# A change to a kernel

A Trainium2 kernel in Tile for eight cores. Each change is traced through the code before it is run; then its result is given, and at the end why.

## The inputs

From the reference program:

~~~python
D_MODEL = 1024
BATCH = 1
SEQ = 256
DEPTH = 2
GRID_W = 64
CTX_LEN = 256
QBLK = 128
EPS = 1e-6
NEG_INF = -1e30
ROPE_DIM = 64
ROPE_BASE = 10000.0
N_MOD = 9
FFN_DIM = 2816
FFN_RES = 0.5
N_BRANCH = 3
DIFF_D = 64
DIFF_HEADS = D_MODEL // (2 * DIFF_D)
DIFF_V = 2 * DIFF_D
WIN_HEAD_DIM = 64
WIN_Q_HEADS = D_MODEL // WIN_HEAD_DIM
WIN_KV_HEADS = WIN_Q_HEADS // 4
WIN_GROUP = WIN_Q_HEADS // WIN_KV_HEADS
WINDOW = 128
WIN_SCALE = WIN_HEAD_DIM ** -0.5
MLA_HEADS = D_MODEL // 128
MLA_Q_RANK = 384
MLA_KV_RANK = 256
MLA_NOPE = 128
MLA_ROPE = ROPE_DIM
MLA_V = 128
MLA_SCALE = (MLA_NOPE + MLA_ROPE) ** -0.5
MIX_SPLITS = (
    DIFF_HEADS * 2 * DIFF_D,
    DIFF_HEADS * 2 * DIFF_D,
    DIFF_HEADS * DIFF_V,
    WIN_Q_HEADS * WIN_HEAD_DIM,
    WIN_KV_HEADS * WIN_HEAD_DIM,
    WIN_KV_HEADS * WIN_HEAD_DIM,
    MLA_Q_RANK,
    MLA_KV_RANK,
    MLA_ROPE,
    N_BRANCH * D_MODEL,
)
MIX_IN = sum(MIX_SPLITS)
_drawn_inputs = setup_float32
def setup_float32(seed: int = 0) -> dict:
    key = jax.random.key(0)
    ks = jax.random.split(key, 19)
    nrm = lambda k, shape, scale: scale * jax.random.normal(k, shape, jnp.float32)
    return {
        'x': nrm(ks[0], (BATCH, SEQ, D_MODEL), 1.0),
        'c': nrm(ks[1], (BATCH, D_MODEL), 1.0),
        'ctx': nrm(ks[2], (BATCH, CTX_LEN, D_MODEL), 1.0),
        'c_ctx': nrm(ks[3], (D_MODEL,), 1.0),
        'ada_w': nrm(ks[4], (DEPTH, D_MODEL, N_MOD * D_MODEL), 0.3 * D_MODEL ** -0.5),
        'ada_b': nrm(ks[5], (DEPTH, N_MOD * D_MODEL), 0.02),
        'norm_g': 1.0 + nrm(ks[6], (DEPTH, 6, D_MODEL), 0.02),
        'ffn_w_in': nrm(ks[7], (DEPTH, 2, D_MODEL, 2 * FFN_DIM), D_MODEL ** -0.5),
        'ffn_w_out': nrm(ks[8], (DEPTH, 2, FFN_DIM, D_MODEL), FFN_DIM ** -0.5),
        'mix_w_in': nrm(ks[9], (DEPTH, D_MODEL, MIX_IN), D_MODEL ** -0.5),
        'diff_lambda': nrm(ks[10], (DEPTH, 4, DIFF_D), 0.1),
        'diff_subln_g': 1.0 + nrm(ks[11], (DEPTH, DIFF_V), 0.02),
        'win_sink': nrm(ks[12], (DEPTH, WIN_Q_HEADS), 0.5),
        'mla_q_norm_g': 1.0 + nrm(ks[13], (DEPTH, MLA_Q_RANK), 0.02),
        'mla_kv_norm_g': 1.0 + nrm(ks[14], (DEPTH, MLA_KV_RANK), 0.02),
        'mla_w_uq': nrm(ks[15], (DEPTH, MLA_Q_RANK, MLA_HEADS * (MLA_NOPE + MLA_ROPE)), MLA_Q_RANK ** -0.5),
        'mla_w_ukv': nrm(ks[16], (DEPTH, MLA_KV_RANK, MLA_HEADS * (MLA_NOPE + MLA_V)), MLA_KV_RANK ** -0.5),
        'branch_w': nrm(ks[17], (DEPTH, N_BRANCH, D_MODEL, D_MODEL), D_MODEL ** -0.5),
        'mix_w_out': nrm(ks[18], (DEPTH, D_MODEL, D_MODEL), D_MODEL ** -0.5),
    }
def setup_float32(seed=0):
    import zlib
    import numpy as np
    out = dict(_drawn_inputs(seed))
    spreads = {}
    factors = {'norm_g': 5.389,
     'diff_lambda': 5.383,
     'diff_subln_g': 8.0,
     'win_sink': 8.0,
     'mla_q_norm_g': 8.0,
     'mla_kv_norm_g': 8.0}
    for name, (base, spread) in spreads.items():
        noise = np.random.default_rng([zlib.crc32(name.encode()), seed]).standard_normal(out[name].shape)
        drawn = base * np.exp(spread * noise) if base else spread * noise
        out[name] = jnp.asarray(drawn.astype(out[name].dtype))
    for name, factor in factors.items():
        out[name] = (out[name] * factor).astype(out[name].dtype)
    return out
def setup_inputs():
    return {k: jnp.asarray(v).astype(jnp.bfloat16) for k, v in setup_float32(0).items()}
~~~

## The kernel

This version passes the check below. Parts that the changes do not touch are left out, as marked.

~~~python
import math
import numpy as np
import concourse.bass as bass
from concourse import mybir
BF = mybir.dt.bfloat16
F16 = mybir.dt.float16
F32 = mybir.dt.float32
AF = mybir.ActivationFunctionType
ALU = mybir.AluOpType
AX = mybir.AxisListType
ALL = ("core_a", "core_b", "hbm")
NCORE = 8
G8 = [list(range(8))]
D = 1024
KB = 8
EPS = 1e-6
FF = 352
MT = [(0, 128), (128, 128), (256, 96)]
def input_shard_spec():
    return {
        "x": (None, ALL, None),
        "ctx": (None, ALL, None),
        "mla_w_uq": (None, None, ALL),
        "mla_w_ukv": (None, None, ALL),
        "branch_w": (None, None, None, ALL),
    }
# ... lines 27 to 46 left out
SWAP = [i ^ 16 for i in range(32)]
def kernel(tc, ins, outs):
    nc = tc.nc
    from contextlib import ExitStack
    with ExitStack() as st:
        _body(tc, nc, ins, outs[0], st)
def _body(tc, nc, ins, out, st):
    V, S, GP = nc.vector, nc.scalar, nc.gpsimd
    def nosync(after, before):
        tc.add_manual_dep(
            after.ins, before.ins.name,
            mybir.DependencyInfo(mybir.DependencyClass.NoSync, mybir.DependencyReason.DATA), reason="order")
    class InOrder:
        def __init__(self, eng):
            self.eng, self.last = eng, None
        def __getattr__(self, name):
            def f(*a, **k):
                i = getattr(self.eng, name)(*a, **k)
                if self.last is not None:
                    nosync(i, self.last)
                self.last = i
                return i
            return f
    PE = InOrder(nc.tensor)
    class After:
        def __init__(self, eng, ins):
            self.eng, self.first = eng, ins
        def __getattr__(self, name):
            def f(*a, **k):
                i = getattr(self.eng, name)(*a, **k)
                nosync(i, self.first)
                return i
            return f
# ... lines 80 to 83 left out
    wp = st.enter_context(tc.sbuf_pool(name="wp", bufs=2))
    ap_ = st.enter_context(tc.sbuf_pool(name="act", bufs=1))
    tmp = st.enter_context(tc.sbuf_pool(name="tmp", bufs=2))
    pbig = st.enter_context(tc.psum_pool(name="pbig", bufs=4))
# ... lines 88 to 91 left out
    sm0 = cst.tile([16, 128], BF, name="sm0")
    sy.dma_start(out=sm0[0:8, :], in_=ins["c"].rearrange("o (k p) -> (o k) p", p=128))
    idf = cst.tile([128, 128], F32, name="idf")
    S.dma_start(out=idf[:], in_=nc.inline_tensor(ident_np, name="c_ident")[:, :])
    S.dma_start(out=sm0[8:16, :], in_=ins["c_ctx"].rearrange("(k p) -> k p", p=128))
    xin = tmp.tile([64, D], BF, name="xin", tag="rpa2", bufs=1)
# ... lines 98 to 100 left out
    sm1 = cst.tile([96, 128], BF, name="sm1")
    sm2 = cst.tile([18, 128], BF, name="sm2")
    sm3 = cst.tile([12, 128], BF, name="sm3")
# ... lines 104 to 107 left out
    def wdma(o, i):
        ins_ = sy.dma_start(out=o, in_=i)
        if gate[0] is not None:
            tc.add_manual_dep(
# ... lines 112 to 114 left out
        if len(whist) >= depth[0]:
            tc.add_manual_dep(
# ... lines 117 to 121 left out
    def wdma_k(t, src, parts=2):
        n = 8 // parts
        for h in range(parts):
            wdma(t[:, n * h : n * h + n, :], src[:, n * h : n * h + n, :])
    def load_ada(l, b0, n, t):
        src = ins["ada_w"][l].rearrange("(k p) n -> p k n", p=128)
        wdma_k(t, src[:, :, bass.ds(pid * (n * 128) + b0 * 128, n * 128)], parts=2 if n < 6 else 4 if n < 9 else 8)
    ada0 = wp.tile([128, KB * 1216], BF, name="ada0", tag="wmix")
# ... lines 130 to 132 left out
    def load_bias(l, b0, n, r0):
        sy.dma_start(
            out=sm2[r0 : r0 + n, :],
            in_=ins["ada_b"][l, bass.ds(pid * (n * 128) + b0 * 128, n * 128)].rearrange("(i p) -> i p", p=128),
        )
# ... lines 138 to 141 left out
    def load_ffn(l, f):
        n = 4 if (l, f) == (0, 0) else 2
        win = wp.tile([128, KB, 2, FF], BF, name=f"win{l}{f}", tag="win")
        src = ins["ffn_w_in"][l, f].rearrange("(k p) (h j) -> p k h j", p=128, h=2)
        for h in range(2):
            wdma_k(win[:, :, h, :], src[:, :, h, bass.ds(pid * FF, FF)], n)
        if (l, f) == (1, 1):
            return win, None
        wout = wp.tile([128, 3, D], BF, name=f"wout{l}{f}", tag="wout")
        for k, (m0, M) in enumerate(MT):
            wdma(wout[0:M, k, :], ins["ffn_w_out"][l, f, bass.ds(pid * FF + m0, M), :])
        return win, wout
    wlast = {}
    def load_last_pair(t, r):
        src = ins["ffn_w_out"][1, 1, r * FF : r * FF + 256, :]
        for k in range(2):
            wdma(t[:, k, :], src[k * 128 : k * 128 + 128, :])
        wlast[r, 0], wlast[r, 1] = t[:, 0, :], t[:, 1, :]
    def load_last_rest(t, r):
        wdma(t[0:96, :], ins["ffn_w_out"][1, 1, r * FF + 256 : r * FF + 352, :])
        wlast[r, 2] = t[0:96, :]
    def load_last_a():
        t = wp.tile([128, KB * 1216], BF, name="wlast_m", tag="wmix")[:, 0 : 9 * D].rearrange("p (k n) -> p k n", k=9)
        for r in range(4):
            load_last_pair(t[:, 2 * r : 2 * r + 2, :], r)
        load_last_rest(t[:, 8, :], 0)
    def load_last_b():
        for i in range(2):
            t = wp.tile([128, 3, D], BF, name=f"wlast_o{i}", tag="wout")
            load_last_pair(t[:, 0:2, :], 4 + i)
            load_last_rest(t[:, 2, :], 1 + i)
        t = wp.tile([128, KB, 2, FF], BF, name="wlast_i", tag="win")
        t = t[:].rearrange("p k h j -> p (k h j)")[:, 0 : 5 * D].rearrange("p (k n) -> p k n", k=5)
        load_last_pair(t[:, 0:2, :], 6)
        y = ap_.tile([128, 2, D], BF, name="wlast_y", tag="Y1", bufs=1)
# ... lines 177 to 179 left out
        y = ap_.tile([128, 2, D], BF, name="wlast_p", tag="P1", bufs=1)
# ... lines 181 to 188 left out
    cosT = cst.tile([128, 256], F32, name="cosT")
    wdma(o=cosT[:], i=nc.inline_tensor(cos_np, name="c_cos")[:, :])
    sinT = cst.tile([128, 256], F32, name="sinT")
    wdma(o=sinT[:], i=nc.inline_tensor(sin_np, name="c_sin")[:, :])
    maskT = cst.tile([128, 2, 128], F32, name="maskT")
    wdma(o=maskT[:], i=nc.inline_tensor(mask_np, name="c_mask")[:, :, :])
    oneh = cst.tile([128, 8], F32, name="oneh")
# ... lines 196 to 199 left out
    dl = cst.tile([128, 512], BF, name="dl")
    wdma(o=dl[:], i=ins["diff_lambda"].rearrange("l a d -> (l a d)").partition_broadcast(128))
    sink = cst.tile([128, 2, 2], BF, name="sink")
    for l in range(2):
        wdma(o=sink[:, l, :], i=ins["win_sink"][l, bass.ds(pid * 2, 2)].partition_broadcast(128))
    NW = 1216
    def load_mix(l):
        w = wp.tile([128, KB, NW], BF, name=f"wmix{l}", tag="wmix")
        src = ins["mix_w_in"][l].rearrange("(k p) n -> p k n", p=128)
        def ld(dst, width, base, off):
            wdma_k(w[:, :, dst : dst + width], src[:, :, bass.ds(off + base, width)])
# ... lines 211 to 220 left out
        uq = wp.tile([128, 3, 192], BF, name=f"uq{l}", tag="uq")
        wdma(uq[:], ins["mla_w_uq"][l].rearrange("(k p) n -> p k n", p=128))
        ukv = wp.tile([128, 2, 256], BF, name=f"ukv{l}", tag="ukv")
# ... lines 224 to 227 left out
    def load_mix2(l):
        bw = wp.tile([128, 3, KB, 128], BF, name=f"bw{l}", tag="bw", bufs=1)
        for b in range(3):
            wdma_k(bw[:, b, :, :], ins["branch_w"][l, b].rearrange("(k p) n -> p k n", p=128))
        wo = wp.tile([128, KB, D], BF, name=f"wo{l}", tag="wo", bufs=1)
        wdma_k(wo[:], ins["mix_w_out"][l].rearrange("(k p) n -> p k n", p=128), 4)
        return bw, wo
# ... lines 235 to 237 left out
    def batch_b():
        depth[0] = 2
        mixw2[0] = load_mix2(0)
        ffn_w[0, 1] = load_ffn(0, 1)
        adaw[1] = wp.tile([128, KB * 1216], BF, name="ada1", tag="wmix")[:, 0 : KB * 1152].rearrange(
            "p (k n) -> p k n", k=KB)
        load_ada(1, 0, 9, adaw[1])
        ffn_w[1, 0] = load_ffn(1, 0)
        depth[0] = 1
        mixw[1] = load_mix(1)
        depth[0] = 2
        mixw2[1] = load_mix2(1)
    def batch_c():
        ffn_w[1, 1] = load_ffn(1, 1)
        load_last_a()
    identh = cst.tile([128, 128], F16, name="identh")
    V.tensor_copy(identh[:], idf[:])
    identb = cst.tile([128, 128], BF, name="identb")
    V.tensor_copy(identb[:], idf[:])
    onesb = cst.tile([128, 128], BF, name="onesb")
    V.memset(onesb[:], 1.0)
    onesd = cst.tile([128, 128], BF, name="onesd")
    V.memset(onesd[:], 1.0 / D)
    onesf = cst.tile([128, 128], F32, name="onesf")
    V.memset(onesf[:], 1.0)
    p0 = ptp.tile([128, 16], BF, name="p0", tag="tp")
    PE.transpose(p0[:], sm0[:], identb[0:16, 0:16])
    cT = p0[:].rearrange("p (s k) -> p s k", s=2)
    th = tmp.tile([128, 2, KB], F32, name="th_c", tag="thc")
# ... lines 267 to 270 left out
    sc = tmp.tile([128, 2, KB], F32, name="sc", tag="scc")
    silu = cst.tile([128, 2, 2, KB], F16, name="silu")
# ... lines 273 to 276 left out
    def exchange(dst, src, stream, **kind):
        n0 = len(nc.cur_bb.bb.instructions)
        def new():
            return [
                i for i in nc.cur_bb.bb.instructions[n0:]
                if isinstance(i, mybir.InstRemoteDMABroadcastHostgenTriggerAnt)]
        with tc.collective(replica_groups=G8, shared_outs=[dst], sems=1, stream=stream) as cc:
            ready = new()
            if len(triggers) >= 2:
                for i in ready:
                    tc.add_manual_dep(
# ... lines 288 to 293 left out
    def ag(dst, src, pat="R p f -> S p R f", stream=None):
        exchange(dst, src, stream, repeat=pat)
    def a2a(dst, src, pat="R p S f -> S p R f", stream=None):
        exchange(dst, src, stream, rearrange=pat)
    mods = {}
    def ada_part(l, adat, m0, n, r0, pe_after=None, v_after=None):
        ps = ppj.tile([128, n, 4], F32, name=f"ada_ps{l}{m0}", tag="pj")
        for i in range(n):
            for k in range(KB):
# ... lines 303 to 305 left out
                )
                if pe_after is not None and i == 0 and k == 0:
                    nosync(m_, pe_after)
        own = cst.tile([128, n, 2], F32, name=f"own{l}{m0}")
        hi = tmp.tile([128, n, 2], F32, name=f"adhi{l}{m0}", tag=f"adhi{m0}")
        v_ = V.tensor_tensor(
            hi[:], ps[:, :, 0:2], s2[:, r0 : r0 + n].unsqueeze(2).to_broadcast([128, n, 2]), ALU.add)
        if v_after is not None:
            nosync(v_, v_after)
        V.tensor_tensor(own[:], ps[:, :, 2:4], hi[:], ALU.add)
        g = cst.tile([128, n * KB, 2], F32, name=f"mods{l}{m0}")
# ... lines 317 to 320 left out
    def mk_coef(l, which, parts="AG"):
        shift, scale, gate = 3 * which, 3 * which + 1, 3 * which + 2
        if "A" in parts:
            A = cst.tile([128, KB, 2], F32, name=f"A{l}{which}")
# ... lines 325 to 328 left out
        if "G" in parts:
            Gt = cst.tile([128, KB, 2], F32, name=f"G{l}{which}")
# ... lines 331 to 334 left out
    epsT = cst.tile([128, 1], F32, name="epsT")
    V.memset(epsT[:], EPS)
    def rsqrt(src, shape, name):
        v = tmp.tile(shape, F32, name=name + "v", tag=f"rv{shape[1:]}")
        S.activation(v[:], src, AF.Ln, bias=epsT[:])
        r = tmp.tile(shape, F32, name=name + "r", tag=f"rr{shape[1:]}")
        S.activation(r[:], v[:], AF.Exp, scale=-0.5)
        return r
    def bc_t(a):
        return a.unsqueeze(2).to_broadcast([128, KB, 32])
    def bc_k(a):
        return a.unsqueeze(1).to_broadcast([128, KB, 32])
    def sumsq(src, nm):
        sq = tmp.tile([128, KB, 32], BF, name=nm + "sq", tag="sq")
        S.activation(sq[:], src, AF.Square)
        return sq
    def sumsq_mm(sq, nm):
        ps = ppj.tile([128, 32], F32, name=nm + "ss", tag="pj")
        for k in range(KB):
            PE.matmul(ps[:], lhsT=onesd[:], rhs=sq[:, k, :], start=(k == 0), stop=(k == KB - 1))
        return ps
    xres = {}
    hg_op = []
    def pre_norm(s, l, which, nm):
        xr = xres[s]
        sq = sumsq(xr[:], nm + "p")
        A, Sh, _ = coef[l, which]
        xa = tmp.tile([128, KB, 32], F32, name=nm + "xa", tag="xa")
        hg_op.append(V.tensor_tensor(xa[:], xr[:], bc_t(A[:, :, s]), ALU.mult))
        yield
        ss = sumsq_mm(sq, nm + "p")
        rs = rsqrt(ss[:], [128, 32], nm + "pr")
        V.tensor_tensor(xa[:], xa[:], bc_k(rs[:]), ALU.mult)
        hg_op.append(hgather(s, xa, Sh, nm))
    def hgather(s, xa, Sh, nm):
        g = ap_.tile([128, KB, 256], F16, name=nm + "hg", tag=f"hg{s}", bufs=1)
        hm = tmp.tile([128, KB, 32], F16, name=nm + "hm", tag="hm")
        gs = g[:].rearrange("p k (r t) -> p k r t", r=8)
        n = KB if s == 1 else 4
        for h in range(0, KB, n):
            k = slice(h, h + n)
            i = V.tensor_tensor(
                hm[:, k, :], xa[:, k, :], Sh[:, k, s].unsqueeze(2).to_broadcast([128, n, 32]), ALU.add)
            ag(gs[:, k], hm[:, k, :], "R p k t -> S p k R t", stream=f"g{s}{h}")
        hg[s] = g
        return i
    def post_norm(s, l, which, P, nm):
        if which == 1:
            Y = tmp.tile([128, 8, 32], F16, name=nm + "Y", tag=f"Mg{s}", bufs=1)
            a2a(Y[:], P[:].rearrange("p (s t) -> p s t", s=8), stream=f"y{s}")
            yield
            ps = ppj.tile([128, KB, 32], F32, name=nm + "ys", tag="pj")
# ... lines 387 to 391 left out
        else:
            Y = P[1]
            yield
            ps = ppj.tile([128, KB, 32], F32, name=nm + "ys", tag="pj")
# ... lines 396 to 402 left out
        yg = tmp.tile([128, KB, 32], F32, name=nm + "yg", tag="xa")
# ... lines 404 to 408 left out
        xn = ap_.tile([128, KB, 32], F32, name=nm + "xn", tag=f"xres{s}", bufs=2)
        V.tensor_tensor(xn[:], yg[:], xres[s][:], ALU.add)
        xres[s] = xn
    def post_pre(s, l, which, P, nm, nxt):
        yield from post_norm(s, l, which, P, nm)
        if nxt is not None:
            yield from pre_norm(s, l if nxt else l + 1, nxt, nm + "n")
    def run(g):
        for _ in g:
            pass
    def step(g, n=1):
        for _ in range(n):
            next(g, None)
    def evac_partial(psy, P, j):
        o = P[:, j // 2, :, 2 * (j % 2) : 2 * (j % 2) + 2, :].rearrange("p s k t -> p k s t")
        i = psy[:].rearrange("p k (s t) -> p k s t", s=8)
        if j % 2 == 1:
            S.activation(o, i, AF.Copy)
        else:
            V.tensor_copy(o, i)
    class Ffn:
        def __init__(self, s, l, f, nm):
            self.s, self.nm = s, nm
            self.win, self.wout = ffn_w[l, f]
            self.z = tmp.tile([128, 3, 256], F16, name=nm + "z", tag=f"z{s}", bufs=1)
        def up(self, hg, mi):
            m0, M = MT[mi]
            nm = self.nm
            pa = ppj.tile([128, 256], F32, name=nm + f"a{mi}", tag="pj")
            pb = pbig.tile([128, 256], F32, name=nm + f"b{mi}", tag="big")
            for h, ps in ((0, pa), (1, pb)):
                for k in range(KB):
                    self.pe = PE.matmul(
                        ps[0:M, :], lhsT=self.win[:, k, h, m0 : m0 + M], rhs=hg[:, k, :],
                        start=(k == 0), stop=(k == KB - 1))
                if h == 0:
                    a = tmp.tile([128, 256], F32, name=nm + f"ca{mi}", tag="ffa")
                    V.tensor_scalar(a[0:M, :], pa[0:M, :], -44.0, None, ALU.max)
                    e = tmp.tile([128, 256], F32, name=nm + f"e{mi}", tag="ffe")
# ... lines 448 to 453 left out
        def down(self):
            nm = self.nm
            s = self.s
            P = ap_.tile([128, 2, 8, 4, 32], F16, name=nm + "P", tag=f"P{s}", bufs=1)
            Y = ap_.tile([128, 2, 8, 128], F16, name=nm + "Y", tag=f"Y{s}", bufs=1)
            self.P = (P, Y)
            psy = []
            def mms(j, i, kt):
                mb = 2 * j + i
                K = MT[kt][1]
                PE.matmul(
                    psy[j][:, i, :], lhsT=self.wout[0:K, kt, mb * 128 : mb * 128 + 128], rhs=self.z[0:K, kt, :],
                    start=(kt == 0), stop=(kt == 2))
            def begin(j):
                psy.append(pbig.tile([128, 2, 256], F32, name=nm + f"y{j}", tag="big"))
                mms(j, 0, 0)
                mms(j, 0, 1)
# ... lines 471 to 484 left out
    def rope(dst, src, cs, sn, P, n, nm):
        c_ = cs.unsqueeze(1).to_broadcast([P, n, 256])
        s_ = sn.unsqueeze(1).to_broadcast([P, n, 256])
        sh = tmp.tile([128, n, 256], F32, name=nm + "sh", tag=f"rsh{n}", bufs=1)
        V.stream_shuffle(sh[0:P].rearrange("p n t -> p (n t)"), src.rearrange("p n t -> p (n t)"), SWAP)
        a = tmp.tile([128, n, 256], F32, name=nm + "ra", tag=f"rpa{n}", bufs=1)
        V.tensor_tensor(a[0:P], src, c_, ALU.mult)
        V.tensor_tensor(sh[0:P], sh[0:P], s_, ALU.mult)
        V.tensor_tensor(dst, a[0:P], sh[0:P], ALU.add)
    SC = 0.125
    MSC = (192.0) ** -0.5
    def mix(l, prev):
        last = l == 1
        w, uq, ukv = mixw[l]
        nm = f"m{l}"
        qs = [0] if last else [0, 1]
        def proj_to(o, s, c0, M=128):
            for k in range(KB):
                i = PE.matmul(o, lhsT=w[:, k, c0 : c0 + M], rhs=hg[s][:, k, :], start=(k == 0), stop=(k == KB - 1))
            return i
        def proj(s, c0, tagn):
            ps = ppj.tile([128, 256], F32, name=nm + tagn, tag="pj")
            proj_to(ps[:], s, c0)
            return ps
        L = {}
        after_dve = []
        def latent(s):
            ps = ppj.tile([128, 256], F32, name=nm + f"lat{s}", tag="pj")
            first = proj_to(ps[:], s, 512)
            if s == 0:
                gate[0] = first
                (batch_c if last else batch_b)()
            LPf = tmp.tile([128, 130], F32, name=nm + f"LP{s}", tag="LP")
            LP = LPf[:].bitcast(F16)
            sq = tmp.tile([128, 256], BF, name=nm + f"lsq{s}", tag="lsq")
# ... lines 520 to 523 left out
            pss = ppj.tile([128, 2], F32, name=nm + f"lss{s}", tag="pj")
# ... lines 525 to 529 left out
            Lg = ap_.tile([128, 8, 130], F32, name=nm + f"L{s}", tag=f"L{s}", bufs=1)
            ag(Lg[:], LPf[:], stream="m")
            L[s] = (Lg[:].bitcast(F16), Lg[:, :, 128:130])
        DKQ = ap_.tile([128, 4, 256], F16, name=nm + "DKQ", tag="DKQ")
        WKQ = ap_.tile([128, 4, 256], F16, name=nm + "WKQ", tag="WKQ")
        KN = ap_.tile([128, 512], F16, name=nm + "KN", tag="KN")
        VD = ap_.tile([128, 4, 192], F16, name=nm + "VD", tag="VD")
        VM = ap_.tile([128, 4, 128], F16, name=nm + "VM", tag="VM")
        QN, QR, TG = {}, {}, {}
        def qk(s, T, cq, ck, tagn):
            pool, tag = (pbig, "big") if s == 0 else (ppj, "pj")
            ps = pool.tile([128, 2, 256], F32, name=nm + tagn + str(s), tag=tag)
            if s == 0:
# ... lines 543 to 547 left out
                if after_dve and V is nc.vector:
                    V = After(nc.vector, after_dve[0])
                rope(T[:, 0:2, :], ps[:], cosT[:], sinT[:], 128, 2, nm + tagn)
                V = V0
# ... lines 552 to 559 left out
        def vals(s, tb):
            pv = ppj.tile([128, 256], F32, name=nm + f"v{s}{tb}", tag="pj")
            for k in range(KB):
                PE.matmul(
                    pv[:, 0:192], lhsT=hg[s][:, k, tb * 128 : tb * 128 + 128], rhs=w[:, k, 1024:1216],
                    start=(k == 0), stop=(k == KB - 1))
            S.activation(VD[:, 2 * s + tb, :], pv[:, 0:192], AF.Copy)
        def gate_(s, b):
            if s not in TG:
                TG[s] = ap_.tile([128, 3, 256], F32, name=nm + f"TG{s}", tag=f"TG{s}")
            ps = proj(s, 640 + b * 128, f"g{s}{b}")
            a = TG[s][:, b, :]
            V.tensor_scalar(a, ps[:], -44.0, None, ALU.max)
            S.activation(a, a, AF.Exp, scale=-1.0)
            S.activation(a, a, AF.Ln, bias=1.0)
            S.activation(a, a, AF.Exp, scale=-1.0)
        rsq = {}
        def mla_up(s):
            Lg, stat = L[s]
            sv = tmp.tile([128, 2, 2], F32, name=nm + f"sv{s}", tag="sv")
            i = V.tensor_tensor(sv[:, 0, :], stat[:, 0, :], stat[:, 1, :], ALU.add)
            if s == 0:
                nosync(i, hg_op[-1])
            V.tensor_tensor(sv[:, 1, :], stat[:, 3, :], stat[:, 4, :], ALU.add)
            V.tensor_tensor(sv[:, 0, :], sv[:, 0, :], stat[:, 2, :], ALU.add)
            V.tensor_scalar(sv[:, 0, :], sv[:, 0, :], 256.0 / 384.0, None, ALU.mult)
            rs = tmp.tile([128, 4], F32, name=nm + f"lrs{s}", tag="lrs")
            S.activation(sv[:], sv[:], AF.Ln, bias=epsT[:], scale=1.0 / 256.0)
            S.activation(rs[:], sv[:].rearrange("p a b -> p (a b)"), AF.Exp, scale=-0.5)
            if s in qs:
                rq = tmp.tile([128, 2], F32, name=nm + f"rq{s}", tag="rq")
                V.tensor_scalar(rq[:], rs[:, 0:2], MSC, None, ALU.mult)
                rsq[s] = rq
            dg = tmp.tile([128, 2, 128], F32, name=nm + f"dg{s}", tag="dg", bufs=1)
            i = V.tensor_tensor(
                dg[:], idf[:].unsqueeze(1).to_broadcast([128, 2, 128]),
                rs[:, 2:4].unsqueeze(2).to_broadcast([128, 2, 128]), ALU.mult)
            if s == 0:
                after_dve[:] = [i]
            yield
            psb = ppj.tile([128, 256], F32, name=nm + f"psb{s}", tag="pj")
            PE.matmul(psb[:], lhsT=onesf[:], rhs=dg[:].rearrange("p a b -> p (a b)"), start=True, stop=True)
            rb = tmp.tile([128, 256], F32, name=nm + f"rb{s}", tag="rb")
            S.activation(rb[:], psb[:], AF.Copy)
            yield
            ps = ppj.tile([128, 256], F32, name=nm + f"kn{s}", tag="pj")
            for k in range(2):
                PE.matmul(ps[:], lhsT=ukv[:, k, 0:128], rhs=Lg[:, 3 + k, 0:256], start=(k == 0), stop=(k == 1))
            V.tensor_tensor(KN[:, s * 256 : s * 256 + 256], ps[:], rb[:], ALU.mult)
            if s in qs:
                yield
                ps = ppj.tile([128, 256], F32, name=nm + f"qr{s}", tag="pj")
                for k in range(3):
                    PE.matmul(ps[0:64, :], lhsT=uq[:, k, 128:192], rhs=Lg[:, k, 0:256], start=(k == 0), stop=(k == 2))
                QR[s] = ap_.tile([64, 256], F16, name=nm + f"QR{s}", tag=f"QR{s}")
                if s == 0:
                    rope(QR[s][:].unsqueeze(1), ps[0:64, :].unsqueeze(1), cosT[0:64, :], sinT[0:64, :], 64, 1, nm + "qrr")
                else:
                    S.activation(QR[s][:], ps[0:64, :], AF.Copy)
                yield
                ps = ppj.tile([128, 256], F32, name=nm + f"qn{s}", tag="pj")
                for k in range(3):
                    PE.matmul(ps[:], lhsT=uq[:, k, 0:128], rhs=Lg[:, k, 0:256], start=(k == 0), stop=(k == 2))
                QN[s] = ap_.tile([128, 256], F16, name=nm + f"QN{s}", tag=f"QN{s}")
                S.activation(QN[s][:], ps[:], AF.Copy)
            for tb in range(2):
                yield
                pv = ppj.tile([128, 256], F32, name=nm + f"vm{s}{tb}", tag="pj")
                for k in range(2):
                    PE.matmul(
                        pv[:, 0:128], lhsT=Lg[:, 3 + k, tb * 128 : tb * 128 + 128], rhs=ukv[:, k, 128:256],
                        start=(k == 0), stop=(k == 1))
                S.activation(VM[:, 2 * s + tb, :], pv[:, 0:128], AF.Copy, scale=rs[:, 2 + tb : 3 + tb])
        Yg = {}
        class Pair:
            def __init__(self, s, emits, scale, un, sink=False, light=False):
                self.light = light
                self.s, self.un, self.nk = s, un, 512 if s == 0 else 256
                nk = self.nk
                mx = tmp.tile([128, 2], F32, name=un + "mx", tag="mx", bufs=4)
                pss = []
                for c in range(2):
                    pss.append(pbig.tile([128, 512], F32, name=un + f"S{c}", tag="big"))
                rest = [emits[c](pss[c]) for c in range(2)]
                for c in range(2):
                    ps = pss[c]
                    if rest[c] is not None:
                        rest[c]()
                    i = V.reduce_max(mx[:, c : c + 1], ps[:, 0:nk], AX.X, negate=True)
                nb_ = tmp.tile([128, 2], F32, name=un + "nb", tag="nb", bufs=4)
                self.nb_, self.pss, self.sink, self.scale = nb_, pss, sink, scale
                if sink:
                    V.scalar_tensor_tensor(nb_[:], mx[:], scale, sinkn[:, l, :], ALU.mult, ALU.min)
                elif isinstance(scale, float):
                    V.tensor_scalar(nb_[:], mx[:], scale, None, ALU.mult)
                else:
                    V.tensor_tensor(nb_[:], mx[:], scale[:], ALU.mult)
            def exps(self):
                un, nk, nb_, pss, scale = self.un, self.nk, self.nb_, self.pss, self.scale
                den = tmp.tile([128, 2], F32, name=un + "den", tag="den", bufs=4)
                sc = [scale, scale] if isinstance(scale, float) else [scale[:, 0:1], scale[:, 1:2]]
                self.Pt = []
                for c in range(2):
                    Pt = tmp.tile([128, 512], F16, name=un + f"P{c}", tag="Pt", bufs=4)
                    i = S.activation(
                        Pt[:, 0:nk], pss[c][:, 0:nk], AF.Exp, bias=nb_[:, c : c + 1], scale=sc[c],
                        accum_out=den[:, c : c + 1])
                    self.Pt.append(Pt)
                self.den = den
                if self.sink:
                    self.es = tmp.tile([128, 2], F32, name=un + "es", tag="es", bufs=4)
                    V.tensor_tensor(self.es[:], nb_[:], sinkf[:, l, :], ALU.add)
                    S.activation(self.es[:], self.es[:], AF.Exp)
            def recip(self):
                if self.sink:
                    V.tensor_tensor(self.den[:], self.den[:], self.es[:], ALU.add)
                self.rc = tmp.tile([128, 2], F32, name=self.un + "rc", tag="rc", bufs=4)
                V.reciprocal(self.rc[:], self.den[:])
                return self.rc
            def turn(self):
                nb = self.nk // 128
                pT = ptp.tile([128, 2, 4, 128], F16, name=self.un + "pT", tag="tp")
                self.PT = []
                for c in range(2):
                    for b in range(nb):
                        PE.transpose(pT[:, c, b, :], self.Pt[c][:, b * 128 : b * 128 + 128], identh[:])
                for c in range(2):
                    T = tmp.tile([128, 4, 128], F16, name=self.un + f"PT{c}", tag="PT", bufs=4)
                    if c == 0 or self.light:
                        V.tensor_copy(T[:, 0:nb, :], pT[:, c, 0:nb, :])
                    else:
                        S.activation(T[:, 0:nb, :], pT[:, c, 0:nb, :], AF.Copy)
                    self.PT.append(T)
            def pv(self, c, U, Vt):
                nb = self.nk // 128
                b0 = 0 if self.s == 0 else 2
                for b in range(nb):
                    PE.matmul(U, lhsT=self.PT[c][:, b, :], rhs=Vt(b0 + b), start=(b == 0), stop=(b == nb - 1))
        def kq(s, T, r0, qb):
            q = T[r0 : r0 + 64, 0 if s == 0 else 3, qb * 128 : qb * 128 + 128]
            k = T[r0 : r0 + 64, 1:3, :] if s == 0 else T[r0 : r0 + 64, 2, :]
            return q, k.rearrange("p a t -> p (a t)") if s == 0 else k
        def gather(s, b, yh, gain=None):
            un = nm + f"y{s}{b}"
            pt = ppj.tile([128, 2, 128], F16, name=un + "yt", tag="pj")
            for qb in range(2):
                PE.transpose(pt[:, qb, :], yh[:, qb, :], identh[:])
            pay = tmp.tile([128, 256], F16, name=un + "pay", tag="pay")
            src = pt[:].rearrange("p a b -> p (a b)")
            if gain is None:
                S.activation(pay[:], src, AF.Copy)
            else:
                S.activation(pay[:], src, AF.Copy, scale=gain)
            Yt = ap_.tile([128, 8, 256], F16, name=nm + f"Yg{s}{b}", tag=["Y", "P", "hg"][b] + str(s), bufs=1)
            ag(Yt[:], pay[:], stream=f"h{s}{b}")
            Yg[s, b] = Yt
        class Diff:
            b = 0
            def __init__(self, s):
                self.s = s
                self.p = {}
                self.nq = 2
            def scores(self, qb):
                def emit(c):
                    def f(ps):
                        q, k = kq(self.s, DKQ, 64 * c, qb)
                        PE.matmul(ps[:, 0 : 512 if self.s == 0 else 256], lhsT=q, rhs=k, start=True, stop=True)
                    return f
                if qb == 0:
                    s = self.s
                    self.yu = tmp.tile([128, 2, 128], F32, name=nm + f"yu{s}", tag="yu")
                    self.ssq = tmp.tile([128, 2], F32, name=nm + f"ssq{s}", tag="ssq")
                self.p[qb] = Pair(self.s, [emit(0), emit(1)], SC, nm + f"d{self.s}{qb}")
            def turn(self, qb):
                self.p[qb].turn()
            def values(self, qb):
                if qb == 0:
                    self.U = pu.tile([128, 2, 2, 128], F32, name=nm + f"dU{self.s}", tag="u")
                U, yu, rc = self.U, self.yu, self.p[qb].recip()
                V.tensor_tensor(rc[:, 1:2], rc[:, 1:2], nlam[:, l : l + 1], ALU.mult)
                for c in range(2):
                    self.p[qb].pv(c, U[:, qb, c, :], lambda b: VD[:, b, 0:128])
                V.tensor_scalar(yu[:, qb, :], U[:, qb, 0, :], rc[:, 0:1], None, ALU.mult)
                V.scalar_tensor_tensor(yu[:, qb, :], U[:, qb, 1, :], rc[:, 1:2], yu[:, qb, :], ALU.mult, ALU.add)
                jk = tmp.tile([128, 128], BF, name=nm + f"jk{self.s}{qb}", tag="jk")
                S.activation(jk[:], yu[:, qb, :], AF.Square, accum_out=self.ssq[:, qb : qb + 1])
                if qb == 1:
                    s = self.s
                    rs = tmp.tile([128, 2], F32, name=nm + f"drs{s}", tag="drs")
                    S.activation(rs[:], self.ssq[:], AF.Ln, bias=epsT[:], scale=1.0 / 128)
                    S.activation(rs[:], rs[:], AF.Exp, scale=-0.5)
                    self.yh = tmp.tile([128, 2, 128], F16, name=nm + f"yh{s}", tag="yh", bufs=3)
                    V.tensor_tensor(self.yh[:], yu[:], rs[:].unsqueeze(2).to_broadcast([128, 2, 128]), ALU.mult)
            def done(self):
                gather(self.s, 0, self.yh, sg[:, l : l + 1])
        class Win(Diff):
            b = 1
            def scores(self, qb):
                def emit(c):
                    def f(ps):
                        s = self.s
                        q, k = kq(s, WKQ, 64 * c, qb)
                        PE.matmul(ps[:, 0 : 512 if s == 0 else 256], lhsT=q, rhs=k, start=True, stop=(s == 1))
                        if s == 0:
                            o = 128 - qb * 128
                            return lambda: PE.matmul(
                                ps[:, o : o + 128], lhsT=identb[:], rhs=maskb[:, qb, :], start=False, stop=True)
                    return f
                self.p[qb] = Pair(self.s, [emit(0), emit(1)], SC, nm + f"w{self.s}{qb}", sink=True, light=True)
            def values(self, qb):
                s = self.s
                if qb == 0:
                    self.U = pu.tile([128, 2, 2, 64], F32, name=nm + f"wU{s}", tag="u")
                    self.yh = tmp.tile([128, 2, 2, 64], F16, name=nm + f"wyh{s}", tag="yh", bufs=3)
                self.p[qb].recip()
                for c in range(2):
                    self.p[qb].pv(c, self.U[:, qb, c, :], lambda b: VD[:, b, 128:192])
                V.tensor_tensor(
                    self.yh[:, qb], self.U[:, qb], self.p[qb].rc[:].unsqueeze(2).to_broadcast([128, 2, 64]), ALU.mult)
            def done(self):
                gather(self.s, 1, self.yh[:].rearrange("p a h d -> p a (h d)"))
        class Mla(Diff):
            b = 2
            def __init__(self, s):
                super().__init__(s)
                self.nq = 1
            def scores(self, _):
                s = self.s
                def emit(qb):
                    def f(ps):
                        q0 = qb * 128
                        if s == 0:
                            PE.matmul(ps[:, 0:512], lhsT=QN[s][:, q0 : q0 + 128], rhs=KN[:, 0:512], start=True, stop=False)
                            for s2_ in range(2):
                                PE.matmul(
                                    ps[:, s2_ * 256 : s2_ * 256 + 256], lhsT=QR[s][:, q0 : q0 + 128],
                                    rhs=L[s2_][0][0:64, 5, 0:256], start=False, stop=(s2_ == 1))
                        else:
                            PE.matmul(ps[:, 0:256], lhsT=QN[s][:, q0 : q0 + 128], rhs=KN[:, 256:512], start=True, stop=False)
                            PE.matmul(
                                ps[:, 0:256], lhsT=QR[s][:, q0 : q0 + 128], rhs=L[1][0][0:64, 5, 0:256],
                                start=False, stop=True)
                    return f
                self.p[0] = Pair(s, [emit(0), emit(1)], rsq[s], nm + f"c{s}", light=True)
            def values(self, _):
                s = self.s
                U = pu.tile([128, 2, 128], F32, name=nm + f"cU{s}", tag="u")
                self.yh = tmp.tile([128, 2, 128], F16, name=nm + f"cyh{s}", tag="yh", bufs=3)
                rc = self.p[0].recip()
                for qb in range(2):
                    self.p[0].pv(qb, U[:, qb, :], lambda b: VM[:, b, :])
                V.tensor_tensor(self.yh[:], U[:], rc[:].unsqueeze(2).to_broadcast([128, 2, 128]), ALU.mult)
            def done(self):
                gather(self.s, 2, self.yh)
        mg = {}
        def branch(s, b):
            bw, _ = mixw2[l]
            if b == 0:
                mg[s] = tmp.tile([128, 256], F32, name=nm + f"mg{s}", tag="mg")
            ps = ppj.tile([128, 256], F32, name=nm + f"br{s}{b}", tag="pj")
            for k in range(KB):
                PE.matmul(ps[:], lhsT=bw[:, b, k, :], rhs=Yg[s, b][:, k, :], start=(k == 0), stop=(k == KB - 1))
            if b == 0:
                V.tensor_tensor(mg[s][:], TG[s][:, b, :], ps[:], ALU.mult)
            else:
                t = tmp.tile([128, 256], F32, name=nm + f"mt{s}{b}", tag="mt")
                V.tensor_tensor(t[:], TG[s][:, b, :], ps[:], ALU.mult)
                o = mg[s]
                if b == 2:
                    o = tmp.tile([128, 256], F16, name=nm + f"mh{s}", tag="mh")
                V.tensor_tensor(o[:], mg[s][:], t[:], ALU.add)
                mg[s] = o if b == 2 else mg[s]
        up = {s: mla_up(s) for s in range(2)}
        lat = {s: latent(s) for s in range(2)}
        qkg = {("k", s): qk(s, DKQ, 0, 128, "dk") for s in range(2)}
        qkg.update({("w", s): qk(s, WKQ, 256, 384, "wk") for s in range(2)})
        unit = {}
        for s in qs:
            unit["D", s], unit["W", s], unit["M", s] = Diff(s), Win(s), Mla(s)
        post = {}
        def do(tok):
            c, a = tok[0], [int(x) for x in tok[1:] if x.isdigit()]
            if c == "P":
                step(prev)
                after_dve[:] = [hg_op[-1]]
            elif c == "l":
                step(lat[a[0]])
            elif c == "k":
                step(qkg["k", a[0]])
            elif c == "w":
                step(qkg["w", a[0]])
            elif c == "v":
                vals(a[0], a[1])
            elif c == "g":
                gate_(a[0], a[1])
            elif c == "u":
                step(up[a[0]])
            elif c == "b":
                branch(a[0], a[1])
            elif c == "x":
                if a[0] not in post:
                    post[a[0]] = post_pre(a[0], l, 1, mg[a[0]], f"l{l}pm{a[0]}", 2)
                step(post[a[0]])
            elif c == "H":
                warm(int(tok[1:]))
            elif c == "h":
                warm(int(tok[1:]), ppj, "pj")
            elif c == "L":
                load_last_b()
            elif c == "a":
                ada_part(1, adaw[1], 0, 9, 9)
            else:
                u = unit[tok[1], a[0]]
                if c == "E":
                    u.done()
                else:
                    {"A": u.scores, "X": lambda q: u.p[q].exps(), "B": u.turn, "C": u.values}[c](*a[1:])
        for tok in START.split():
            do(tok)
        nonlocal V, S
        V, S = InOrder(nc.vector), InOrder(nc.scalar)
        V.last = hg_op[-1]
        for tok in (ORDER1 if last else ORDER0).split():
            do(tok)
        if last:
            run(post[0])
        V, S = nc.vector, nc.scalar
        if last:
            return None
        for q in range(3):
            mk_coef(1, q)
        return post[1]
    START = """
        l0 k0 P l0 v00 P k0 v01 w0 P
    """
    ORDER0 = """
        u0 g01 w0 H8 u0 H4 k1 g10 AD01 l1 u0 l1 XD01 AD00 v10 XD00 u0 BD01 u1 w1 u0 BD00 AW00 AW01 u1 v11 u1 XW00 u1
        CD00 u1 CD01 u1 BW00 XW01 g12 AM00 u1 BW01 u0 CW00 XM00 u0 AD10 CW01 XD10 ED0 AD11 BM00 XD11 g00 AW10
        BD10 EW0 CM00 XW10 AW11 EM0 BD11 CD10 g02 CD11 b00 AM10 BW10 XW11 b01 XM10 b02 BW11 x0 g11 CW10 CW11
        BM10 ED1 EW1 CM10 x0 EM1 x0 b10 b11 x0 b12 x1 a
    """
    ORDER1 = """
        u0 g01 g02 H8 u0 H4 k1 w0 u0 AD00 u0 l1 XD00 l1 AD01 L w1 XD01 BD00 AW00 v10 v11 u1 XW00 u0 AW01 u1
        BD01 CD00 u1 u0 CD01 u1 u0 XW01 BW00 AM00 ED0 BW01 h6 CW00 h2 CW01 XM00 BM00 h2 EW0 u1 CM00 h4 EM0 g00
        b00 b01 h5 b02 x0
    """
    def ffn_stage(l, f, which, nxt, nm, prev=None):
        F = {s: Ffn(s, l, f, nm + str(s)) for s in range(2)}
        for mi in range(3):
            u = F[0].up(hg[0], mi)
            step(u)
            if prev is not None and mi > 0:
                step(prev)
            run(u)
            if prev is not None and mi == 0:
                step(prev)
        d = F[0].down()
        step(d)
        if prev is not None:
            run(prev)
        first = (l, f) == (0, 0)
        u = F[1].up(hg[1], 0)
        if first:
            step(u)
        run(d)
        p0 = post_pre(0, l, which, F[0].P, nm + "p0", nxt)
        step(p0)
        run(u)
        if first:
            run(F[1].up(hg[1], 1))
            ada_part(0, ada0b, 2, 7, 2)
            mk_coef(0, 0, "G")
            step(p0)
        else:
            step(p0)
            u = F[1].up(hg[1], 1)
            step(u)
            step(p0)
            step(u)
        u = F[1].up(hg[1], 2)
        step(u)
        if first:
            mk_coef(0, 1)
            mk_coef(0, 2)
        step(p0)
        step(u)
        d = F[1].down()
        step(d)
        run(p0)
        if first:
            late_consts(hg_op[-1])
        run(d)
        p1 = post_pre(1, l, which, F[1].P, nm + "p1", nxt)
        step(p1)
        return p1
    def warm(n, pool=pu, tag="u"):
        ps = pool.tile([128, 256], F32, name=f"warm{n}", tag=tag)
        for i in range(n):
            PE.matmul(ps[:, 0:256], lhsT=identh[:], rhs=warmh[:], start=True, stop=True)
    warmh = cst.tile([128, 256], F16, name="warmh")
    GP.memset(warmh[:], 0.0)
    hg = {}
    xhat = {}
    def start_x():
        for h in range(2):
            pt = pbig.tile([128, 4, 64], BF, name=f"xt{h}", tag="big")
            for k in range(4):
                kk = h * 4 + k
                PE.transpose(pt[:, k, :], xin[:, kk * 128 : kk * 128 + 128], identb[0:64, 0:64])
            for s in range(2):
                V.tensor_copy(xres[s][:, 4 * h : 4 * h + 4, :], pt[:, :, 32 * s : 32 * s + 32])
    for s in range(2):
        xres[s] = ap_.tile([128, KB, 32], F32, name=f"xr0{s}", tag=f"xres{s}", bufs=2)
    start_x()
    p2 = pbig.tile([128, 18], BF, name="p2", tag="big")
    PE.transpose(p2[:], sm2[:], identb[0:18, 0:18])
    s2 = cst.tile([128, 18], F32, name="s2")
    V.tensor_copy(s2[:], p2[:])
    ada_part(0, ada0a, 0, 2, 0)
    p1 = pbig.tile([128, 96], BF, name="p1", tag="big")
    PE.transpose(p1[:], sm1[:], identb[0:96, 0:96])
    nT = cst.tile([128, 2, 6, KB], F32, name="nT")
    V.tensor_copy(nT[:].rearrange("p l s k -> p (l s k)"), p1[:])
    iss = {s: sumsq_mm(sumsq(xres[s][:], f"i{s}"), f"i{s}") for s in range(2)}
    def start_hat(s):
        rs = rsqrt(iss[s][:], [128, 32], f"i{s}")
        xhat[s] = tmp.tile([128, KB, 32], F32, name=f"xhat{s}", tag="xa")
        return V.tensor_tensor(xhat[s][:], xres[s][:], bc_k(rs[:]), ALU.mult)
    start_hat(0)
    mk_coef(0, 0, "A")
    started = None
    for s in range(2):
        if s == 1:
            nosync(start_hat(1), started)
        A, Sh, _ = coef[0, 0]
        V.tensor_tensor(xhat[s][:], xhat[s][:], bc_t(A[:, :, s]), ALU.mult)
        started = hgather(s, xhat[s], Sh, f"i{s}")
    warm(19)
    cosL = sinL = gown = nlam = sinkf = sinkn = sg = maskb = None
    def late_consts(after):
        nonlocal V, cosL, sinL, gown, nlam, sinkf, sinkn, sg, maskb
        V = After(nc.vector, after)
        p3 = pbig.tile([128, 12], BF, name="p3", tag="big")
        PE.transpose(p3[:], sm3[:], identb[0:12, 0:12])
        s3 = cst.tile([128, 12], F32, name="s3")
        V.tensor_copy(s3[:], p3[:])
        maskb = cst.tile([128, 2, 128], BF, name="maskb")
        V.tensor_copy(maskb[:], maskT[:])
        prod = tmp.tile([128, 2, 2, 64], F32, name="prod", tag="rpa1", bufs=1)
        dl5 = dl[:].rearrange("p (l a b d) -> p l a b d", l=2, a=2, b=2)
        V.tensor_tensor(prod[:], dl5[:, :, :, 0, :], dl5[:, :, :, 1, :], ALU.mult)
        lsum = cst.tile([128, 2, 2], F32, name="lsum")
        V.tensor_reduce(lsum[:], prod[:], AX.X, ALU.add)
        lexp = cst.tile([128, 2, 2], F32, name="lexp")
        S.activation(lexp[:], lsum[:], AF.Exp)
        nlam = cst.tile([128, 2], F32, name="nlam")
        linit = [0.8 - 0.6 * math.exp(-0.3 * l) for l in range(2)]
        V.tensor_tensor(nlam[:], lexp[:, :, 1], lexp[:, :, 0], ALU.subtract)
        for l in range(2):
            V.tensor_scalar(nlam[:, l : l + 1], nlam[:, l : l + 1], -linit[l], None, ALU.add)
        sinkf = cst.tile([128, 2, 2], F32, name="sinkf")
        V.tensor_copy(sinkf[:], sink[:])
        sinkn = cst.tile([128, 2, 2], F32, name="sinkn")
        V.tensor_scalar(sinkn[:], sink[:], -1.0, None, ALU.mult)
        gl = cst.tile([128, 2, 8], F32, name="gl")
        V.memset(gl[:], 1.0)
        V.tensor_copy(gl[:, :, 0:3], s3[:, 2:8].rearrange("p (l k) -> p l k", l=2))
        V.tensor_copy(gl[:, :, 3:5], s3[:, 8:12].rearrange("p (l k) -> p l k", l=2))
        V.tensor_tensor(gl[:], gl[:], oneh[:].unsqueeze(1).to_broadcast([128, 2, 8]), ALU.mult)
        gown = cst.tile([128, 2], F32, name="gown")
        V.tensor_reduce(gown[:], gl[:], AX.X, ALU.add)
        sg = cst.tile([128, 2], F32, name="sg")
        for l in range(2):
            V.tensor_scalar(sg[:, l : l + 1], s3[:, l : l + 1], 1.0 - linit[l], None, ALU.mult)
        cosL = cst.tile([128, 2, 256], F32, name="cosL")
        V.tensor_scalar(cosL[:, 0, :], cosT[:], -1.0, oneh[:, 5:6], ALU.add, ALU.mult)
        for l in range(2):
            V.tensor_scalar(cosL[:, 1 - l, :], cosL[:, 0, :], 1.0, gown[:, 1 - l : 2 - l], ALU.add, ALU.mult)
        sinL = cst.tile([128, 256], F32, name="sinL")
        V.tensor_scalar(sinL[:], sinT[:], oneh[:, 5:6], None, ALU.mult)
        V = nc.vector
    b = ffn_stage(0, 0, 0, 1, "l0a")
    b = mix(0, b)
# ... lines 1043 to 1046 left out
    F = Ffn(0, 1, 1, "l1b0")
    Zg = []
    for mi, (m0, M) in enumerate(MT):
        run(F.up(hg[0], mi))
        z = tmp.tile([128, 8, 32], F16, name=f"Zg{mi}", tag=["Mg0", "Mg1", "Zg"][mi], bufs=1)
        a2a(z[0:M], F.z[0:M, mi, :].rearrange("p (s t) -> p s t", s=8), stream=f"z{mi}")
        Zg.append(z)
    def hj(a):
        return a.rearrange("p (j h) t -> p h j t", h=2)
    def turn(src, name):
        pt = pbig.tile([128, 2, 128], F32, name=name, tag="big")
        for h in range(2):
            PE.transpose(pt[:, h, :], src[:, h].rearrange("p j t -> p (j t)"), idf[:])
        return pt
    xp = tmp.tile([128, 2, 4, 32], F32, name="xp", tag="xa")
    V.tensor_copy(xp[:], hj(xres[0][:]))
    xTd = ap_.tile([128, 352], F32, name="xTd", tag="P0", bufs=1)
# ... lines 1064 to 1068 left out
    ps = ppj.tile([128, KB, 32], F32, name="lastY", tag="pj")
# ... lines 1070 to 1076 left out
    Gt = coef[1, 2][2]
    sq = sumsq(ps[:], "last")
    yg = tmp.tile([128, 2, 4, 32], F32, name="lastyg", tag="xa")
    V.tensor_tensor(yg[:], hj(ps[:]), hj(bc_t(Gt[:, :, 0])), ALU.mult)
    ss = sumsq_mm(sq, "last")
    rs = xTd[:, 320:321]
    V.tensor_tensor_reduce(jd, ss[:], diag, 1.0, 0.0, ALU.mult, ALU.add, rs)
    S.activation(rs, rs, AF.Ln, bias=epsT[:])
    S.activation(rs, rs, AF.Exp, scale=-0.5)
    xt = tmp.tile([128, 2, 128], BF, name="xt", tag="rsh2", bufs=1)
    Xw = wp.tile([128, KB * 1216], BF, name="Xg", tag="wmix")
# ... lines 1088 to 1098 left out
~~~

## The check

Each version is built for the chip and then run in the instruction-level simulator with its race detector on. The run must end, and the outputs must be finite and agree with the reference within bounds. A version can fail by a data race, a semaphore race, a deadlock, NaN or inf, wrong values, a read of memory that it has not written, or a refusal by the build. The simulator fills memory that was never written with NaN and refuses most reads of bytes that still belong to an earlier tile. Tile gives a tile its slot at its first write; tiles of one tag take their slots in the order in which the code first writes them, while other ready work may be reordered; a deadlock over slots is found when the kernel is built. The race detector takes semaphore waits and drains, with what follows from them, as order. Queue order serves between TensorE's matmuls and transposes, except in the row-tile case below; on another engine it does not order a compute instruction's write after an earlier compute instruction's read, whatever the distance. It also counts as data races, when nothing orders them, two engines on one PSUM bank and 32-partition quadrant, reads included; two matmuls from different row tiles of one tiling mode into one bank and quadrant; and two Pool instructions in which different Q7 cores both read or both write the same 16 partitions, the cores being counted from each operand's start partition. A wait on an engine's compute instruction covers its earlier compute instructions. Most reads of SBUF or PSUM bytes last written under another tensor's name are refused, padding included.

## Change 1, to the kernel above

~~~diff
--- before.py
+++ after.py
@@ -710,7 +710,7 @@
                 S.activation(pay[:], src, AF.Copy)
             else:
                 S.activation(pay[:], src, AF.Copy, scale=gain)
-            Yt = ap_.tile([128, 8, 256], F16, name=nm + f"Yg{s}{b}", tag=["Y", "P", "hg"][b] + str(s), bufs=1)
+            Yt = ap_.tile([128, 8, 256], F16, name=nm + f"Yg{s}{b}", tag=["Y", "P", "hg"][b] + str(s) if b < 2 or not last else "P1", bufs=1)
             ag(Yt[:], pay[:], stream=f"h{s}{b}")
             Yg[s, b] = Yt
         class Diff:
@@ -901,7 +901,7 @@
     ORDER1 = """
         u0 g01 g02 H8 u0 H4 k1 w0 u0 AD00 u0 l1 XD00 l1 AD01 L w1 XD01 BD00 AW00 v10 v11 u1 XW00 u0 AW01 u1
         BD01 CD00 u1 u0 CD01 u1 u0 XW01 BW00 AM00 ED0 BW01 h6 CW00 h2 CW01 XM00 BM00 h2 EW0 u1 CM00 h4 EM0 g00
-        b00 b01 h5 b02 x0
+        b00 b01 b02 x0
     """
     def ffn_stage(l, f, which, nxt, nm, prev=None):
         F = {s: Ffn(s, l, f, nm + str(s)) for s in range(2)}
~~~

### Trace

1. The hunks.
   - Hunk 1, in `gather`: the tag of `Yt`, a [128, 8, 256] F16 tile of pool `ap_` with `bufs=1`. For `b < 2`, or when `last` is false, the tag is as before. For b=2 in the last layer, "hg0" becomes "P1".
   - Hunk 2, in `ORDER1`: token `h5` goes, that is `warm(5, ppj, "pj")`, one "pj" PSUM tile with five matmuls.

2. Parse of hunk 1. The conditional binds looser than `+`, so the tag is `(["Y","P","hg"][b] + str(s))` or "P1". `last` is a local of `mix`, visible in `gather`. In layer 0, `not last` is true, so all six tiles keep their tags. In layer 1, `qs = [0]`, so the units are D, W and M for s=0. Their tags become Y0, P0 and P1. Only `Yg[0, 2]` moves.

3. Size. `Yt` takes 8*256*2 = 4096 bytes per partition. The other "P1" tiles are `P` of `Ffn.down` for s=1, 2*8*4*32*2 = 4096, and `wlast_p`, 2*1024*2 = 4096. The slot does not grow. The operand is still an SBUF F16 destination of `ag`, which is legal as before.

4. Hunk 2. `warm` writes a `ps` that nothing reads; its only inputs are `identh` and `warmh`. Its removal takes away no data and no wait that another instruction needs. The "pj" tag has one user fewer, and the PE chain simply joins `b01` to `b02`. No fault arises here.

5. Who else uses "P1" in layer 1, and in what order? `mix(1, ...)` runs `ORDER1`. Token `L` stands in its first line, before `w1`, and calls `load_last_b()`, which makes `y = ap_.tile([128, 2, D], BF, name="wlast_p", tag="P1", bufs=1)`. Token `EM0` stands in the second line and calls `u.done()`, hence `gather(0, 2, yh)`. If `wlast_p` is filled by `load_last_b`, its first write precedes that of `Yt` in the code. With one slot, `Yt` then waits until every access of `wlast_p` is over.

6. The lines that fill `wlast_p` are left out. Is it really filled with weights that are needed later? The blocks can be counted. Eight ranks with three K tiles each make 24 blocks of [.., D].
   - `load_last_a`: nine, pairs 0–3 and rest 0.
   - The two "wout" tiles: three each, six in all, pairs 4 and 5 with rests 1 and 2.
   - "win": `5 * D`, five.
   - `wlast_y`: two.
   - `wlast_p`: two.

   The sum is 9+6+5+2+2 = 24, exactly the need. So pair 7 and rests 3 to 7, seven blocks, must occupy three blocks of "win", two of Y1 and two of P1. `wlast_p` therefore holds two blocks of `wlast` for the final down projection.

7. When are those blocks read? The only consumer of `ffn_w_out[1, 1]` is the last FFN. `load_ffn(1, 1)` returns `win, None`, so `Ffn.down` cannot serve there. The matmuls into `ps`, named "lastY", are partly left out, but they stand after the `Zg` loop and multiply the gathered activations `Zg`. Those come from `a2a(z[0:M], F.z[...])` after `F.up(hg[0], mi)`.

8. Does that read depend on `Yg[0, 2]`? Backwards from it:
   - `F.up` reads `hg[0]`, the tile produced by `hgather` in `pre_norm` inside `post[0]`.
   - `post[0]` is `post_pre(0, 1, 1, mg[0], ..., 2)`, whose `a2a(Y[:], P[:]...)` reads `mg[0]`.
   - For b=2, `mg[0]` is the F16 tile `mh`, written from `branch(0, 2)`.
   - `branch(0, 2)` runs `PE.matmul(..., rhs=Yg[s, b][:, k, :])` with `Yg[0, 2]`.

   So the final read of `wlast_p` needs `Yg[0, 2]` to be written, and that write needs the P1 slot, which is released only after the final read. The cycle closes.

9. Could `Yt` instead take the slot first, with `wlast_p` waiting? Tiles of one tag are first written in code order, and the DMAs of `L` come first. Priority cannot swap them. The single slot offers no second place.

10. Was the old tag free of such a cycle? "hg0" was held by layer 1's `hg[0]`, whose last reader is `g00`, the token after `EM0`. That projection reads `hg[0]` and `w` only, never `Yg[0, 2]`, so it could finish and free the slot. Now the following `hgather` of "hg0" waits only for those readers, which is harmless.

11. Weighing. Hunk 2 is inert, and space, shapes and names hold. The P1 cycle is independent of scheduling choices: `Yt` waits for `wlast_p`'s readers, and they wait for `Yt`. It should be met while the build allocates slots, before any data moves, so no race or wrong value can come first. The forecast is a deadlock over the slot of tag "P1".

Verdict before the run: it deadlocks (chance of passing: 3 in 100).

### Result

The version deadlocked.

~~~text
concourse.bass_interp.DeadlockException: Deadlock detected!
Tile m1Yg02_3463 (needed by I-3464, InstRemoteDMABroadcastHostgenTriggerAnt from kernel.py::283) is waiting for a slot of tag 'P1' of pool 'act' (bufs=1); all of that tag's slots are held by wlast_p_3146.
If the tiles on a line above must be live at the same time, raise bufs= for their tag or give some of them another tag.
Core 0, ins I-3466, InstRemoteDMABroadcastHostgenTriggerAnt from kernel.py::291 deadlocked waiting for instruction I-3464, InstRemoteDMABroadcastHostgenTriggerAnt from kernel.py::283 to complete in instruction I-3466
Core 0, ins I-3467, InstRemoteWaitInc from kernel.py::293 deadlocked waiting for instruction I-3466, InstRemoteDMABroadcastHostgenTriggerAnt from kernel.py::291 to complete in instruction I-3467
Core 0, ins I-3467, InstRemoteWaitInc from kernel.py::293 deadlocked waiting for instruction I-3464, InstRemoteDMABroadcastHostgenTriggerAnt from kernel.py::283 to start in instruction I-3467
Core 0, ins I-3505, InstMatmult from kernel.py::64 deadlocked waiting for instruction I-3467, InstRemoteWaitInc from kernel.py::293 to complete in instruction I-3505
Core 0, ins I-3506, InstMatmult from kernel.py::64 deadlocked waiting for instruction I-3467, InstRemoteWaitInc from kernel.py::293 to complete in instruction I-3506
Core 0, ins I-3506, InstMatmult from kernel.py::64 deadlocked waiting for instruction I-3505, InstMatmult from kernel.py::64 to start in instruction I-3506
Core 0, ins I-3507, InstMatmult from kernel.py::64 deadlocked waiting for instruction I-3506, InstMatmult from kernel.py::64 to start in instruction I-3507
Core 0, ins I-3508, 
~~~

## Trying a fix

Steps 5 to 8 found this. Their `Yt` for b=2 is `m1Yg02_3463`, needed by I-3464. The holder `wlast_p_3146` keeps the only "P1" slot. The later lines, I-3466 to I-3506, are the gather and matmuls waiting behind it; the line after I-3507 is cut at I-3508.

~~~diff
--- before.py
+++ after.py
@@ -711,5 +711,5 @@
             else:
                 S.activation(pay[:], src, AF.Copy, scale=gain)
-            Yt = ap_.tile([128, 8, 256], F16, name=nm + f"Yg{s}{b}", tag=["Y", "P", "hg"][b] + str(s) if b < 2 or not last else "P1", bufs=1)
+            Yt = ap_.tile([128, 8, 256], F16, name=nm + f"Yg{s}{b}", tag=["Y", "P", "hg"][b] + str(s) if b < 2 or not last else "hg1", bufs=1)
             ag(Yt[:], pay[:], stream=f"h{s}{b}")
             Yg[s, b] = Yt
~~~

The last-layer tile stays off "hg0", and h5 stays removed. Tag "hg1" is the same 4096 bytes, and the printed layer-1 readers of `hg[1]`, in l1, k1, w1, v10 and v11, stand before EM0 and need no `Yg[0, 2]`. Layer 1 gathers no later `hg[1]`. The remaining risk is a left-out use of tag "hg1", likely absent since the 24 weight blocks are accounted for elsewhere. Chance of passing: 92 in 100.

The patched version passed the check.

The run confirms that a slot of "hg1" breaks the cycle; the patched version was not run on a chip. The patch cures the fault and gives up only the move to "P1". Moving `wlast_p` to "hg1" instead is another place, untested. The forecast's "printed layer-1 readers" is false for k1 and w1: the matmuls of `qk` are left out. That no left-out line took "hg1" earlier was a guess from the block count.

## Why change 1 failed

One slot cannot hold two tiles that must be live together. This follows from Tile's slot scheme, in which tiles of one tag are first written in code order.

Before the change `Yg[0, 2]` used "hg0", whose earlier holder has readers that do not depend on `Yg[0, 2]`, and no later tile in the printed lines asks for "P1" after `wlast_p`.

On a chip. The build stops while the instructions are being ordered, so no program exists and nothing reaches a chip.

The trace in hindsight. The outcome and cause were right. Steps 5 to 8 decided it.

Step 3 is false in "The other "P1" tiles are `P` of `Ffn.down` for s=1 ... and `wlast_p`". Layer 0's `Yg[1, 1]` has tag "P" + "1" too; it is also 8*256*2 = 4096 bytes, so the slot still does not grow.

Steps 6 and 7 rested on left-out lines, namely the fill of `wlast_p` and the reads into `lastY`. Step 7 is false in "partly left out": the tile `ps` named "lastY" is printed, but none of the matmuls into it is. The message settles that `wlast_p` holds the slot, not which instruction reads it last. The patched version still has the token `h5` removed, and it passed, which agrees with step 4.

To carry over. When a tile is moved to another tag with `bufs=1`, list every tile that takes that tag, in code order, and check that no access of an earlier holder depends on the new tile, and that no access of the new tile depends on a later holder.
